# A change to a kernel

A Trainium2 kernel in Tile. Each change is traced through the code before it is run; then its result is given, and at the end why.

## The inputs

From the reference program:

~~~python
D_MODEL = 1024
BATCH = 1
SEQ = 256
DEPTH = 2
DEC_BATCH = 1
DEC_SEQ = 512
PAST_LEN = 128
A_HEADS = 4
A_HEAD_DIM = 128
A_WIDTH = A_HEADS * A_HEAD_DIM
A_CHUNK = 64
B_GROUPS = ((128, 1), (512, 4), (2048, 16))
B_HEADS_PER_GROUP = 4
B_HEADS = B_HEADS_PER_GROUP * len(B_GROUPS)
B_HEAD_DIM = 64
B_WIDTH = B_HEADS * B_HEAD_DIM
B_QBLOCK = 64
C_WIDTH = D_MODEL
CONV_WIDTH = 31
D_FF = 4 * D_MODEL
REL_BUCKETS = 32
REL_MAX_DIST = 1024
AB_IN = 5 * A_WIDTH + 3 * B_WIDTH
AB_OUT = A_WIDTH + B_WIDTH
N_AB = (DEPTH + 1) // 2
N_C = DEPTH // 2
ALPHA = (2 * DEPTH) ** 0.25
BETA = (8 * DEPTH) ** -0.25
LN_EPS = 1e-5
RMS_EPS = 1e-6
NEG_INF = -1e30
kernel_name = 'hybrid_hgrn2_dilated_conformer_encoder'
_drawn_inputs = setup_inputs
def setup_inputs(seed: int = 0) -> dict:
    key = jax.random.key(seed)
    ks = jax.random.split(key, 21)
    def nrm(k, shape, scale):
        return jax.random.normal(k, shape, jnp.float32) * scale
    return {
        'x_prompt': nrm(ks[0], (BATCH, SEQ, D_MODEL), 1.0),
        'x_sample': nrm(ks[1], (DEC_BATCH, DEC_SEQ, D_MODEL), 1.0),
        'rel_bias': nrm(ks[2], (REL_BUCKETS, B_HEADS), 0.5),
        'hgrn_lb': nrm(ks[3], (2, DEPTH + 1, A_WIDTH), 0.5),
        'w_in_ab': nrm(ks[4], (N_AB, D_MODEL, AB_IN), D_MODEL ** -0.5),
        'hgrn_norm': 1.0 + nrm(ks[5], (N_AB, A_WIDTH), 0.05),
        'w_out_ab': nrm(ks[6], (N_AB, AB_OUT, D_MODEL), BETA * AB_OUT ** -0.5),
        'w_in_c': nrm(ks[7], (N_C, D_MODEL, 2 * C_WIDTH), D_MODEL ** -0.5),
        'b_in_c': nrm(ks[8], (N_C, 2 * C_WIDTH), 0.02),
        'dw_c': nrm(ks[9], (N_C, CONV_WIDTH, C_WIDTH), CONV_WIDTH ** -0.5),
        'dw_b_c': nrm(ks[10], (N_C, C_WIDTH), 0.02),
        'cnorm_g': 1.0 + nrm(ks[11], (N_C, C_WIDTH), 0.05),
        'cnorm_b': nrm(ks[12], (N_C, C_WIDTH), 0.02),
        'w_out_c': nrm(ks[13], (N_C, C_WIDTH, D_MODEL), BETA * C_WIDTH ** -0.5),
        'b_out_c': nrm(ks[14], (N_C, D_MODEL), 0.02),
        'ln_mix_g': 1.0 + nrm(ks[15], (DEPTH, D_MODEL), 0.05),
        'ln_mix_b': nrm(ks[16], (DEPTH, D_MODEL), 0.02),
        'mlp_w1': nrm(ks[17], (DEPTH, D_MODEL, D_FF), D_MODEL ** -0.5),
        'mlp_w2': nrm(ks[18], (DEPTH, D_FF, D_MODEL), BETA * D_FF ** -0.5),
        'ln_ffn_g': 1.0 + nrm(ks[19], (DEPTH, D_MODEL), 0.05),
        'ln_ffn_b': nrm(ks[20], (DEPTH, D_MODEL), 0.02),
    }
def setup_inputs(seed=0):
    import zlib
    import numpy as np
    out = dict(_drawn_inputs(seed))
    spreads = {}
    factors = {'rel_bias': 5.792,
     'hgrn_lb': 8.0,
     'hgrn_norm': 7.854,
     'b_in_c': 8.0,
     'dw_b_c': 7.115,
     'cnorm_g': 4.397,
     'cnorm_b': 8.0,
     'b_out_c': 4.076}
    for name, (base, spread) in spreads.items():
        noise = np.random.default_rng([zlib.crc32(name.encode()), seed]).standard_normal(out[name].shape)
        drawn = base * np.exp(spread * noise) if base else spread * noise
        out[name] = __import__('jax').numpy.asarray(drawn.astype(out[name].dtype))
    for name, factor in factors.items():
        out[name] = (out[name] * factor).astype(out[name].dtype)
    return out
~~~

## The kernel

This version passes the check below. Parts that the changes do not touch are left out, as marked.

~~~python
import math
from contextlib import ExitStack
import numpy as np
import concourse.bass as bass
import concourse.tile as tile
from concourse import bacc as _bacc
from concourse import mybir
from concourse.bass_utils import run_bass_kernel_spmd
F32 = mybir.dt.float32
F32R = mybir.dt.float32r
U8 = mybir.dt.uint8
AF = mybir.ActivationFunctionType
ALU = mybir.AluOpType
AX = mybir.AxisListType
PSUM = bass.MemoryType.PSUM
DRAM = bass.MemoryType.DRAM
P = 128
D = 1024
KD = D // P
TS = 512
TP = 256
T = TS + TP
NT = T // P
DFF = 4096
DEPTH = 2
NC = 8
DEFER = 8
EARLY = 4
RAW = 3
WL = 5
WH = 5
BUFS = {"t": 13, "w": 8, "y": 1}
LOW = (500, 500)
HIGH = 3000
# ... lines 35 to 39 left out
FAST = (FAST0, FAST1, FAST2, FAST3)
SLOW = (3, 3, 3, SLOW3)
MIX = (1, 2, 2, 1, 2)
CMIX = (5,)
PT = "s"
NPOS = (0, 2)
FLIP = -1
MARK = 5
WAIT = 7
SYNC = mybir.DependencyInfo(mybir.DependencyClass.Sync, mybir.DependencyReason.DATA)
ORDER = mybir.DependencyInfo(mybir.DependencyClass.NoSync, mybir.DependencyReason.DATA)
BLOCK = (2, 4)
SEL = 44
THIN = 4
BEATS = (2, 2, 2, 3, 2, 2, 3, 2, 2, 1, 1, 2, 0)
LASTBEATS = (5, 4, 2, 3, 3, 3, 3, 3, 3, 2, 2, 3, 0)
ELV = 2
LATE = (-5, -2, -1)
NORM = (60, 60)
PSB = {"g": 3, "s": 3, "c": 2}
ALPHA = (2 * DEPTH) ** 0.25
LN_EPS = 1e-5
RMS_EPS = 1e-6
NEG = -1e30
AW = 512
BW = 768
GROUPS = ((128, 1), (512, 4), (2048, 16))
BUCKETS = 32
MAXDIST = 1024
TAPS = 31
HALO = TAPS // 2
RELW = 383
REP = 32
UPAD = TS + TP + 3 * HALO
UOUT = TS + TP + HALO
SEG = ((0, TS), (TS, TP))
AB = {"g": 8, "e": 1, "at": 1, "qq": 1, "mv": 2, "oa": 4, "ob": 6}
LEVELS = (1, 2, 4, 8, 16, 32, 64)
def _buckets(rel):
    half = BUCKETS // 2
    exact = half // 2
    n = np.abs(rel)
    large = exact + (np.log(np.maximum(n, 1) / exact) / np.log(MAXDIST / exact) * (half - exact)).astype(np.int32)
    large = np.minimum(large, half - 1)
    return np.where(rel > 0, half, 0) + np.where(n < exact, n, large)
def _fm(w):
    n = w.shape[1] // P
    return w.reshape(KD, P, n, P).transpose(2, 1, 0, 3).reshape(n, P, D)
def _bm(w, nf):
    k = w.shape[0] // P
    q = D // nf
    n = w.shape[1] // nf
    return w.reshape(k // q, q, P, n, nf).transpose(0, 3, 2, 1, 4).reshape(k // q, n, P, D)
class Kernel:
    def __init__(self, tc, ins, outs, ctx):
# ... lines 95 to 97 left out
        self.turn = 0
        self.mark = None
        self.flight = []
        self.x = [None, None]
        self.plan = []
        self.ready = {}
# ... lines 104 to 106 left out
    def name(self, s):
        self.n += 1
        return f"{s}_{self.n}"
    def pool(self, ctx, name, bufs, **kw):
        kw.setdefault("reuse_waits", "tile")
        return ctx.enter_context(self.tc.tile_pool(name=name, bufs=bufs, **kw))
    def sb(self, pool, shape, tag, dt=F32, bufs=None):
        kw = {} if bufs is None else {"bufs": bufs}
        return pool.tile(shape, dt, tag=tag, name=self.name(tag), **kw)
    def ps(self, tag):
        if tag == "s" and not self.post:
            self.turn ^= 1
            tag = "sc"[self.turn]
        return self.psum.tile([P, 512], F32, tag=tag, name=self.name(tag), bufs=PSB[tag])
    def split(self, src, hi, lo, eng=None):
        nc = self.nc
        nc.scalar.activation(hi, src, AF.Copy)
        return (eng or nc.vector).tensor_tensor(lo, src, hi.bitcast(F32), ALU.subtract)
    def advance(self, upto):
        nc = self.nc
        while self.issued < min(upto, len(self.plan)):
# ... lines 128 to 131 left out
            kept = self.kept.get(key)
            if kept is not None:
                nc.sync.dma_start(lo.bitcast(F32), kept)
            hi = self.sb(self.wp, [P, D], "wh", F32R, WH)
            if kept is not None:
                nc.scalar.activation(hi, raw, AF.Copy)
            else:
                sub = self.split(raw, hi, lo, nc.gpsimd if self.issued in self.onpool else None)
                if self.issued in self.lnwait:
                    self.after(sub, self.lnlast, SYNC)
                if key in self.again:
                    self.kept[key] = self.dram.tile([P, D], F32, tag="-".join(map(str, key)), name=self.name("kept"))
# ... lines 144 to 146 left out
    def unit(self, key, ahead=3):
        self.advance(self.taken + 1 + ahead)
        k, hi, lo = self.ready.pop(self.taken)
        assert k == key, (k, key)
        self.taken += 1
        return hi, lo
    def gemm_fm(self, key, ahead=3, segs=(0, 1)):
        out = {}
        for _ in self.gemm_blocks(out, key, ahead, segs):
            pass
        return out
    def gemm_blocks(self, out, key, ahead=3, segs=(0, 1)):
        nc = self.nc
        wh, wl = self.unit(key, ahead)
        for s in segs:
# ... lines 162 to 164 left out
            for k in range(KD):
                h = wh[:, k * P : (k + 1) * P]
                l = wl[:, k * P : (k + 1) * P]
                for j, (w, x) in enumerate(((h, xh), (h, xl), (l, xh))):
                    mm = nc.tensor.matmul(p[:, 0:n], w, x[:, k, :], start=k == 0 and j == 0,
                                          stop=k == KD - 1 and j == 2)
                if k % BLOCK[s] == BLOCK[s] - 1 and k < KD - 1:
# ... lines 172 to 174 left out
    def after(self, ins, mark, how=ORDER):
        self.tc.add_manual_dep(ins.ins, mark.ins.name, how, reason="the first products go first")
    def gemm_tm(self, out, lhs, rhs, first=True, last=True):
        nc = self.nc
        n = len(lhs)
        for k in range(n):
            (ah, al), (wh, wl) = lhs[k], rhs[k]
            for j, (a, w) in enumerate(((ah, wh), (ah, wl), (al, wh))):
                nc.tensor.matmul(out, a, w, start=first and k == 0 and j == 0, stop=last and k == n - 1 and j == 2)
    def bcast_load(self, pool, tag, src):
        t = self.sb(pool, [P, D], tag)
        self.nc.gpsimd.dma_start(t, src.partition_broadcast(P))
        return [t[:, 0:512], t[:, 512:D]]
    def new_x(self, segs=(0, 1)):
        for s in segs:
            self.x[s] = [self.sb(self.xp, [P, KD, SEG[s][1]], f"x{s}{n}", F32R) for n in "hl"]
    def xt(self, k, t):
        s, c = (0, t) if t < 4 else (1, t - 4)
        return tuple(a[:, k, c * P : (c + 1) * P] for a in self.x[s])
    def normalize(self, r, g, b, fast, eng, out):
# ... lines 195 to 210 left out
        else:
# ... lines 212 to 215 left out
            for q in range(2):
                nc.vector.tensor_tensor(half[q], half[q], g[q], ALU.mult)
                self.lnlast = eng.tensor_tensor(half[q], half[q], b[q], ALU.add)
        if out is not None:
            for q in range(2):
                nc.sync.dma_start(out[:, q * 512 : (q + 1) * 512], half[q])
    def transpose_split(self, i, r):
        nc = self.nc
        for q in range(2):
            pt = self.ps(PT)
            for c in range(4):
                k = 4 * q + c
                nc.tensor.transpose(pt[:, c * P : (c + 1) * P], r[:, k * P : (k + 1) * P], self.ident)
            v = pt.rearrange("p (c t) -> p c t", c=4)
            s, c = (0, i) if i < 4 else (1, i - 4)
            self.lastsplit = self.split(v, *(a[:, 4 * q : 4 * q + 4, c * P : (c + 1) * P] for a in self.x[s]))
    def accumulate(self, rt, half, p, first):
        dst = rt[:, half * 512 : (half + 1) * 512]
        if first:
            self.nc.vector.scalar_tensor_tensor(dst, dst, ALPHA, p, ALU.mult, ALU.add)
        else:
            self.nc.vector.tensor_tensor(dst, dst, p, ALU.add)
# ... lines 238 to 254 left out
    def plan_units(self):
# ... lines 256 to 266 left out
        for lo, hi in ((0, 3), (3, 5)):
# ... lines 268 to 270 left out
        def up(l, c, js):
            pl.extend((("w1", l, 4 * c + j), i["w1"][l, 4 * c + j]) for j in js)
        def down(l, c):
            pl.extend((("w2", l, c, half, u), i["w2"][l, 2 * c + u, half]) for half in range(2) for u in range(2))
        def pair(l, c):
            pl.extend((("w2", l, c + u // 2, half, u % 2), i["w2"][l, 2 * c + u, half]) for half in range(2)
                      for u in range(4))
        def conv_in(j):
            pl.extend((("c", j, n), i["w_c"][n * KD + j]) for n in range(2))
        def conv_out(half):
            pl.extend((("oc", half, u), i["w_oc"][u, half]) for u in range(4))
# ... lines 282 to 284 left out
        for step in self.steps():
            n0 = len(pl)
            if step[0] == "cin":
                win = True
            if step[2] == (0, 1):
                win = False
            {"up": up, "down": down, "pair": pair, "cin": conv_in, "cout": conv_out}.get(step[0], lambda *_: None)(*step[1])
            if step[2] == (1,) and (step[0] in ("cin", "cout") or step[0] in ("up", "down", "pair") and step[1][0] == 0):
                again = [key for key, _ in pl[n0:]]
                if step[0] in ("up", "pair") and step[1][1] >= THIN:
# ... lines 295 to 300 left out
    def steps(self):
        both, sm, pr = (0, 1), (0,), (1,)
        first = NC - DEFER
        def chain(l, chunks):
            c0, s0 = chunks[0]
            seq = [("up", (l, c0, range(4)), s0)]
            for (c, s), nxt in zip(chunks, chunks[1:] + [None]):
                if nxt:
                    seq.append(("up", (l, nxt[0], range(1)), nxt[1]))
                seq.append(("down", (l, c), s))
                if nxt:
                    seq.append(("up", (l, nxt[0], range(1, 4)), nxt[1]))
            return seq
# ... lines 314 to 317 left out
        def take(n):
            out = pieces[:n]
            del pieces[:n]
            return out
        def ln(n, s, *parts):
            left = list(range(4) if s == sm else range(4, NT))
            seq = [("ln", (n,), s)]
            for k, mid in parts:
                if k:
                    seq.append(("lt", (n, left[:k]), s))
                    del left[:k]
                seq += mid
            return seq
# ... lines 331 to 349 left out
    def load_x(self):
        nc, i = self.nc, self.i
        self.new_x()
        for k in range(KD):
# ... lines 354 to 359 left out
            if k == 0:
                self.advance(1)
            elif k == WAIT:
                self.advance(2)
    def t(self, tag, dt=F32):
        return self.sb(self.ap, [P, T], tag, dt, AB[tag])
    def ab_consts(self):
        nc, i = self.nc, self.i
        cp = self.abc
        self.mask = self.sb(cp, [P, 6, P], "mask", U8)
        mf = self.t("e").rearrange("p (a b) -> p a b", a=6)
        nc.gpsimd.dma_start(mf, i["lmask"])
        nc.vector.tensor_copy(self.mask, mf)
        lbr = self.sb(cp, [P, 2, 3, 4], "lbr")
        nc.gpsimd.dma_start(lbr, i["lbT"])
# ... lines 375 to 378 left out
        nc.vector.tensor_tensor(mx, mx, lbr[:, :, 2, :], ALU.max)
        nc.vector.tensor_tensor(lbr, lbr, mx[:, :, None, :].to_broadcast([P, 2, 3, 4]), ALU.subtract)
        nc.scalar.activation(lbr, lbr, AF.Exp)
        nc.vector.tensor_tensor(mx, lbr[:, :, 0, :], lbr[:, :, 1, :], ALU.add)
# ... lines 383 to 388 left out
    def bias_tables(self):
# ... lines 390 to 398 left out
        nc.gpsimd.memset(rep[BUCKETS:nr], 1.0)
        nc.gpsimd.tensor_copy(rep[0:BUCKETS], rb.unsqueeze(2).to_broadcast([BUCKETS, 12, REP]))
        rows = self.sb(self.ap, [P, 2, T], "qq", bufs=AB["qq"]).rearrange("p a b -> p (a b)")
        self.bt = []
        for g in range(3):
            p = self.ps("s")
            src = oh[:, g, 0:RELW] if g < 2 else oh2[:, 0:RELW]
            mm = nc.tensor.matmul(p[:, 0:RELW], rep[:, 4 * g : 4 * g + 4, :], src, start=True, stop=True)
            self.after(mm, self.mark, SYNC)
            row = rows[:, g * 384 : g * 384 + RELW]
            nc.vector.tensor_copy(row, p[:, 0:RELW])
            dt = self.dram.tile([P, RELW], F32, tag=f"bt{g}", name=f"bt{g}")
# ... lines 411 to 414 left out
            for a in range(P // REP):
                src = bass.AP(tensor=dt.tensor, offset=dt.offset + shift - REP * a,
                              ap=[[RELW - 1, REP], [REP * RELW, 4], [1, w]])
                dst = t[REP * a : REP * (a + 1), 0 : 4 * w].rearrange("p (h c) -> p h c", h=4)
                nc.gpsimd.dma_start(dst, src)
            if g:
                bk = self.t("mv")[:, 0 : 2 * P].rearrange("p (a b) -> p a b", a=2)
                nc.gpsimd.dma_start(bk, i["block"][:, 2 * (g - 1) : 2 * g, :])
                v = t.rearrange("p (s h c) -> p s h c", s=2, h=4)
                nc.gpsimd.tensor_tensor(v[:, 1], v[:, 0], bk[:, 1][:, None, :].to_broadcast([P, 4, P]), ALU.add)
                if g == 2:
                    nc.gpsimd.tensor_tensor(v[:, 0], v[:, 0], bk[:, 0][:, None, :].to_broadcast([P, 4, P]), ALU.add)
            self.bt.append(t)
        sel = self.t("e")[0:SEL]
        nc.gpsimd.dma_start(sel, i["sel"].rearrange("r j p -> r (j p)"))
        self.selr = self.sb(self.ap, [P, 2, T], "qq", F32R, AB["qq"])[0:SEL, 0, :].rearrange("r (j p) -> r j p", j=6)
        nc.gpsimd.tensor_copy(self.selr.rearrange("r j p -> r (j p)"), sel)
    def perm(self, ap2, g, sample):
        r = GROUPS[g][1]
        return ap2.rearrange("p (r i) -> p i r", r=r)
    def nat(self, ap2, g, sample):
        r = GROUPS[g][1]
        return ap2.rearrange("p (i r) -> p i r", r=r)
    def attn_gemm(self, g):
# ... lines 439 to 454 left out
        for k in range(KD):
            h, l = us[k // 4]
            c = slice((k % 4) * 256, (k % 4 + 1) * 256)
            rhs.append((h[:, c], l[:, c]))
        v = [self.t("mv" if g else "oa") for _ in range(2)]
        for t in range(NT):
            p = self.ps("g")
            ts = slice(t * P, (t + 1) * P)
            self.gemm_tm(p[:, 0:256], [self.xt(k, t) for k in range(KD)], rhs)
            dst = v[t // 3][:, (t % 3) * 256 : (t % 3 + 1) * 256]
# ... lines 465 to 468 left out
        if g:
            r = GROUPS[g][1]
            dv = self.dram.tile([T, 256], F32, tag=f"dv{g}", name=f"dv{g}")
# ... lines 472 to 481 left out
    def attn_jobs(self, g):
        if g == 0:
            jobs = []
            for base, n in ((0, TS), (TS, TP)):
                for q in range(64, n - 64, P):
                    jobs.append(("mid", [(base + q, P, [(base + q - 64) // P, (base + q + 64) // P])]))
                jobs.append(("edge", [(base, 64, [base // P]), (base + n - 64, 64, [(base + n) // P - 1])]))
            return jobs
        return [("s" if t < 4 else "p", [(t * P, P, [t]), ((t + 1) * P, P, [t + 1])]) for t in (0, 2, 4)]
    def attention(self, g, qk, v):
        nc = self.nc
        ob = [self.t("ob"), self.t("ob")]
        for n, (kind, tiles) in enumerate(self.attn_jobs(g)):
            self.flight.append(self.attn_job(g, kind, tiles, qk, v, ob, n % 2))
            self.flight = [job for job in self.flight[::FLIP] if next(job, 0)][::FLIP]
        return ob
    def drain(self):
        while self.flight:
            self.flight = [job for job in self.flight[::FLIP] if next(job, 0)][::FLIP]
    def attn_job(self, g, kind, tiles, qk, v, ob, odd):
# ... lines 502 to 509 left out
        for e in range(2):
            ps = self.ps("s")
            hp = slice(64 * e, 64 * e + 64)
            sb = self.t(("e", "at")[e])[:, 0:512] if odd else self.sb(self.at, [P, 512], "sb")
            sbs.append(sb)
            for ti, (q0, _, kts) in enumerate(tiles):
                for hh in range(2):
                    c0 = (2 * ti + hh) * w
                    nc.tensor.matmul(ps[0:rows, c0 : c0 + w], qk[hh][hp, q0 : q0 + rows],
                                     qk[2 + hh][hp, kts[0] * P : kts[0] * P + w], start=True, stop=True)
            if kind == "mid":
                bias = bt.rearrange("p (h c) -> p h c", h=4)[:, e::2, :]
                ov = sb.rearrange("p (h c) -> p h c", h=2)
                nc.vector.tensor_tensor(ov, ps.rearrange("p (h c) -> p h c", h=2), bias, ALU.add)
            elif kind == "edge":
                for ti, b0 in ((0, 64), (1, 0)):
                    bias = bt.rearrange("p (h c) -> p h c", h=4)[0:64, e::2, b0 : b0 + P]
                    cs = slice(ti * 256, ti * 256 + 256)
                    nc.vector.tensor_tensor(sb[0:64, cs].rearrange("p (h c) -> p h c", h=2),
                                            ps[0:64, cs].rearrange("p (h c) -> p h c", h=2), bias, ALU.add)
            else:
                sp = 0 if kind == "s" else 1
                bias = bt.rearrange("p (s h c) -> p s h c", s=2, h=4)[:, sp, e::2, :]
                for ti in range(2):
                    cs = slice(ti * 256, ti * 256 + 256)
                    nc.vector.tensor_tensor(sb[:, cs].rearrange("p (h c) -> p h c", h=2),
                                            ps[:, cs].rearrange("p (h c) -> p h c", h=2), bias, ALU.add)
# ... lines 537 to 542 left out
            for b in range(nb):
                cs = slice(b * w, (b + 1) * w)
                nc.scalar.activation(sb[0:rows, cs], sb[0:rows, cs], AF.Exp, bias=nm[0:rows, b : b + 1],
                                     accum_out=mx[0:rows, b // 2, 1, 2 * (b % 2) + e : 2 * (b % 2) + e + 1])
        yield 1
        for e in range(2):
            sb = sbs[e]
            pt = self.ps("s")
            for b in range(4):
                nc.tensor.transpose(pt[:, b * P : b * P + rows], sb[0:rows, b * P : (b + 1) * P],
                                    self.ident[0:rows, 0:rows])
            ptsb = self.sb(self.at, [P, 512], "pt")
# ... lines 555 to 561 left out
        yield 1
        po = self.ps("s")
        for ti, (q0, _, kts) in enumerate(tiles):
            for hh in range(2):
                for e in range(2):
                    c0 = (2 * ti + hh) * P
                    for n, kt in enumerate(kts):
                        vv = v[kt // 3][:, (kt % 3) * 256 + (2 * hh + e) * 64 :][:, 0:64]
                        b = (2 * ti + hh) * nk + n
                        nc.tensor.matmul(po[64 * e : 64 * e + 64, c0 : c0 + rows], vv,
                                         pts[e][:, b * P : b * P + rows], start=n == 0, stop=n == len(kts) - 1)
        for hh in range(2):
            if g == 0:
                for ti, (q0, _, kts) in enumerate(tiles):
                    c0 = (2 * ti + hh) * P
                    nc.vector.tensor_copy(ob[hh][:, q0 : q0 + rows], po[:, c0 : c0 + rows])
            else:
                q0 = tiles[0][0]
# ... lines 580 to 584 left out
                dst = ob[hh][:, s0 : s0 + sl].rearrange("p (i r) -> p r i", r=r)[:, r0 : r0 + nr, :]
                src = po.rearrange("p (t h c) -> p t h c", t=2, h=2)[:, :, hh, :]
                if ln <= P:
                    per = P // ln
# ... lines 589 to 604 left out
    def cross_group(self, obs):
        nc = self.nc
        scratch = self.t("e")
        stt = scratch[:, 0:144].rearrange("p (t g k h) -> p t g k h", t=NT, g=3, k=2)
        nc.gpsimd.dma_start(stt.rearrange("p t g k h -> p t (g k h)"),
                            self.scr.rearrange("(t p) g k -> p t (g k)", p=P))
        m = lambda g: stt[:, :, g, 0, :]
        d = lambda g: stt[:, :, g, 1, :]
        mx = scratch[:, 144:168].rearrange("p (t h) -> p t h", t=NT)
        z = scratch[:, 168:192].rearrange("p (t h) -> p t h", t=NT)
        c = scratch[:, 192:264].rearrange("p (t g h) -> p t g h", t=NT, g=3)
        nc.vector.tensor_tensor(mx, m(0), m(1), ALU.max)
        nc.vector.tensor_tensor(mx, mx, m(2), ALU.max)
        for g in range(3):
            nc.vector.tensor_tensor(c[:, :, g, :], m(g), mx, ALU.subtract)
        nc.scalar.activation(c, c, AF.Exp)
        for g in range(3):
            nc.vector.tensor_tensor(d(g), d(g), c[:, :, g, :], ALU.mult)
        nc.vector.tensor_tensor(z, d(0), d(1), ALU.add)
        nc.vector.tensor_tensor(z, z, d(2), ALU.add)
        nc.vector.reciprocal(z, z)
        for g in range(3):
            nc.vector.tensor_tensor(c[:, :, g, :], c[:, :, g, :], z, ALU.mult)
        hl = scratch[:, 264 : 264 + NT * SEL].rearrange("p (t r) -> p t r", t=NT)
        nc.gpsimd.memset(hl, 0.0)
        cv = c.rearrange("p t g h -> p t (g h)")
        self.split(cv, hl[:, :, 0:12].bitcast(F32R), hl[:, :, SEL - 12 : SEL].bitcast(F32R))
        yield 1
        rows = self.t("mv", F32R)[0:SEL]
        for lo, hi in ((0, 4), (4, 6)):
            pr = self.ps("s")
            for t in range(lo, hi):
                nc.tensor.transpose(pr[0:SEL, (t - lo) * P : (t - lo + 1) * P], hl[:, t], self.ident)
            nc.scalar.activation(rows[:, lo * P : hi * P], pr[0:SEL, 0 : (hi - lo) * P], AF.Copy)
        yield 1
        for j in range(6):
            for c0, w in ((0, TS), (TS, TP)):
                pb = self.ps("s")
                nc.tensor.matmul(pb[:, 0:w], self.selr[:, j, :], rows[:, c0 : c0 + w], start=True, stop=True)
                o = obs[j // 2][j % 2][:, c0 : c0 + w]
                nc.vector.tensor_tensor(o, o, pb[:, 0:w], ALU.mult)
            yield 1
    def v_gemm(self, side):
        nc = self.nc
        us = [self.unit(("va", u), 0) for u in range(4)]
        rhs = []
        for k in range(KD):
            h, l = us[k // 2]
            c = slice((k % 2) * 512, (k % 2 + 1) * 512)
            rhs.append((h[:, c], l[:, c]))
        v = [self.sb(self.rp, [P, D], "r") for _ in range(3)]
        for t in range(NT):
            p = self.ps("g")
            ts = slice(t * P, (t + 1) * P)
            xs = [self.xt(k, t) for k in range(KD)]
            for n, k in enumerate(range(KD)):
                self.gemm_tm(p, xs[k : k + 1], rhs[k : k + 1], k == 0, k == KD - 1)
                if n % 4 == 3:
                    next(side, 0)
            dst = v[t // 2][:, (t % 2) * 512 : (t % 2 + 1) * 512]
            if t % 2:
                nc.vector.tensor_copy(dst, p)
            else:
                nc.scalar.activation(dst, p, AF.Copy)
        return v
    def hgrn_gemm(self, h, res):
        nc = self.nc
        segs = ((0, 0, TS), (1, TS, TP))
        pq = {}
        yield from self.gemm_blocks(pq, ("a", h, 0))
        qs = self.t("g")
        for s, c0, w in segs:
            cs = slice(c0, c0 + w)
            nc.scalar.activation(qs[:, cs], pq[s][:, 0:w], AF.Sigmoid)
            nc.vector.tensor_tensor(qs[:, cs], qs[:, cs], pq[s][:, 0:w], ALU.mult)
        yield 1
        ks, fs = [], []
        for d in range(2):
            pz = {}
            yield from self.gemm_blocks(pz, ("a", h, 1 + d))
            f, k = self.t("g"), self.t("g")
            for s, c0, w in segs:
                cs = slice(c0, c0 + w)
                nc.scalar.activation(f[:, cs], pz[s][:, 0:w], AF.Sigmoid)
                nc.scalar.activation(k[:, cs], pz[s][:, 0:w], AF.Sigmoid, scale=-1.0)
            nc.gpsimd.tensor_scalar(f, f, self.omlb[:, d, h : h + 1], self.lb[:, d, h : h + 1], ALU.mult, ALU.add)
            nc.vector.tensor_scalar_mul(k, k, self.omlb[:, d, h : h + 1])
            fs.append(f)
            ks.append(k)
            yield 1
        pg = {}
        yield from self.gemm_blocks(pg, ("a", h, 3))
        gs = self.t("oa")
        for s, c0, w in segs:
            cs = slice(c0, c0 + w)
            nc.scalar.activation(gs[:, cs], pg[s][:, 0:w], AF.Sigmoid)
            nc.vector.scalar_tensor_tensor(gs[:, cs], pg[s][:, 0:w], self.gn[:, h : h + 1], gs[:, cs], ALU.mult,
                                           ALU.mult)
        yield 1
        res[:] = [qs, ks, fs, gs]
    def hgrn(self, h, qs, ks, fs, gs, v):
        nc = self.nc
        vt = lambda c: v[c // 2][:, (c % 2) * 512 + h * P : (c % 2) * 512 + (h + 1) * P]
        segs = ((0, 4), (4, 6))
        kd = self.t("mv")
        nc.gpsimd.tensor_tensor(kd, ks[0], ks[1], ALU.add)
        qq = self.sb(self.ap, [P, 2, T], "qq", bufs=AB["qq"])
        qp = [qq[:, 1, :], qq[:, 0, :]]
        for d in range(2):
            nc.vector.tensor_tensor(qp[d], qs, fs[d], ALU.mult)
        yield 1
        at = self.t("at")
        atv = at.rearrange("p (c t) -> p c t", t=P)
        nc.gpsimd.memset(at, 0.0)
        sv = lambda ap, s: ap.rearrange("p (n two s) -> p n two s", two=2, s=s)
        tot = list(fs)
        def advance(s, d):
            eng = nc.vector if d == 0 else nc.gpsimd
            n = T // (2 * s)
            tv = tot[d].rearrange("p (n two) -> p n two", two=2)
            qh, kh = 1 - d, d
            qv, kv = sv(qp[d], s)[:, :, qh, :], sv(ks[d], s)[:, :, kh, :]
            eng.tensor_tensor(qv, qv, tv[:, :, kh : kh + 1].to_broadcast([P, n, s]), ALU.mult)
            eng.tensor_tensor(kv, kv, tv[:, :, qh : qh + 1].to_broadcast([P, n, s]), ALU.mult)
            nxt = tv[:, :, 0] if s < 32 else self.sb(self.small, [P, n], f"tot{s}", bufs=2)
            eng.tensor_tensor(nxt, tv[:, :, 0], tv[:, :, 1], ALU.mult)
            tot[d] = nxt
        ptop = []
        for li, s in enumerate(LEVELS):
            low = s < 16
            if low:
                kc = self.t("e" if s == ELV else "mv")
                for d in range(2):
                    nc.scalar.activation(sv(kc, s)[:, :, d, :], sv(ks[d], s)[:, :, d, :], AF.Copy)
            for seg, (lo, hi) in enumerate(segs):
                if s == 1:
                    ptop.append(self.ps("s"))
                pl = ptop[seg]
                for c in range(lo, hi):
                    cc = slice(c * P, (c + 1) * P)
                    po = pl[:, (c - lo) * P : (c - lo + 1) * P]
                    if s == 1:
                        rhs = bass.AP(tensor=qq.tensor, offset=qq.offset + c * P,
                                      ap=[qq.ap[0], [2 * s, P // (2 * s)], [T + s, 2], [1, s]])
                        nc.tensor.matmul(po, kc[:, cc], rhs, start=True, stop=True)
                        continue
                    if low:
                        for b in range(P // 32):
                            rr = slice(32 * b, 32 * b + 32)
                            rhs = bass.AP(tensor=qq.tensor, offset=qq.offset + c * P + 32 * b,
                                          ap=[qq.ap[0], [2 * s, 16 // s], [T + s, 2], [1, s]])
                            nc.tensor.matmul(po[rr, rr], kc[:, cc][:, rr], rhs, start=True, stop=True)
                        continue
                    for d in range(2):
                        qh = 1 - d
                        if s == 16:
                            for b in range(4):
                                rr = slice(32 * b, 32 * b + 32)
                                tt = slice(32 * b + 16 * qh, 32 * b + 16 * qh + 16)
                                nc.tensor.matmul(po[rr, tt], ks[d][:, cc][:, rr], qp[d][:, cc][:, tt],
                                                 start=True, stop=True)
                        else:
                            for b in range(P // (2 * s)):
                                rr = slice(2 * s * b + s * d, 2 * s * b + s * d + s)
                                tt = slice(2 * s * b + s * qh, 2 * s * b + s * qh + s)
                                nc.tensor.matmul(po[rr, tt], ks[d][:, cc][:, rr], qp[d][:, cc][:, tt],
                                                 start=True, stop=True)
                if low or s == 64:
                    m = self.mask[:, min(li, 4), :][:, None, :].to_broadcast([P, hi - lo, P])
                    nc.vector.copy_predicated(atv[:, lo:hi, :], m,
                                              pl[:, 0 : (hi - lo) * P].rearrange("p (c t) -> p c t", t=P))
            for d in range(2):
                advance(s, d)
            yield 1
            if s == 1:
                for seg, (lo, hi) in enumerate(segs):
                    for c in range(lo, hi):
                        po = ptop[seg][:, (c - lo) * P : (c - lo + 1) * P]
                        for b in range(P // 32):
                            rr, cc = slice(32 * b, 32 * b + 32), slice(c * P + 32 * b, c * P + 32 * b + 32)
                            nc.tensor.matmul(po[rr, rr], kd[:, cc], qs[:, cc], start=True, stop=True)
                    m = self.mask[:, 5, :][:, None, :].to_broadcast([P, hi - lo, P])
                    nc.vector.copy_predicated(atv[:, lo:hi, :], m,
                                              ptop[seg][:, 0 : (hi - lo) * P].rearrange("p (c t) -> p c t", t=P))
                yield 1
        need = ((0, 1, 2, 4), (3, 2, 1, 5))
        states = []
        for d in range(2):
            pk = self.ps("s")
            for j, c in enumerate(need[d]):
                nc.tensor.transpose(pk[:, j * P : (j + 1) * P], ks[d][:, c * P : (c + 1) * P], self.ident)
            kt = self.sb(self.at, [P, 4, P], "sb")
            nc.scalar.activation(kt.rearrange("p a b -> p (a b)"), pk, AF.Copy)
            pv = self.ps("s")
            for j, c in enumerate(need[d]):
                nc.tensor.matmul(pv[:, j * P : (j + 1) * P], kt[:, j, :], vt(c), start=True, stop=True)
            st = self.sb(self.at, [P, 4, P], "pt")
            nc.vector.tensor_copy(st[:, 0, :], pv[:, 0:P])
            nc.vector.tensor_copy(st[:, 3, :], pv[:, 3 * P : 4 * P])
            for j in (1, 2):
                c = need[d][j]
                nc.vector.scalar_tensor_tensor(st[:, j, :], st[:, j - 1, :], tot[d][:, c : c + 1],
                                               pv[:, j * P : (j + 1) * P], ALU.mult, ALU.add)
            states.append(st)
            yield 1
        src = ({1: 0, 2: 1, 3: 2, 5: 3}, {2: 0, 1: 1, 0: 2, 4: 3})
        po = [self.ps("s"), self.ps("s")]
        sq = self.t("e")
        for seg, (lo, hi) in enumerate(segs):
            for c in range(lo, hi):
                cc = slice(c * P, (c + 1) * P)
                mm = [(at[:, cc], vt(c))]
                for d in range(2):
                    if c in src[d]:
                        mm.append((qp[d][:, cc], states[d][:, src[d][c], :]))
                for n, (l, r) in enumerate(mm):
                    nc.tensor.matmul(po[seg][:, (c - lo) * P : (c - lo + 1) * P], l, r, start=n == 0,
                                     stop=n == len(mm) - 1)
            nc.scalar.activation(sq[:, lo * P : hi * P], po[seg][:, 0 : (hi - lo) * P], AF.Square)
        yield 1
        rs = self.sb(self.small, [P, NT], "rms")
        nc.vector.tensor_reduce(rs, sq.rearrange("p (c t) -> p c t", t=P), axis=AX.X, op=ALU.add)
        nc.scalar.activation(rs, rs, AF.Sqrt, bias=self.rms_eps, scale=1.0 / P)
        nc.vector.reciprocal(rs, rs)
        on = self.t("e")
        onv = on.rearrange("p (c t) -> p c t", t=P)
        o = gs
        for seg, (lo, hi) in enumerate(segs):
            w = (hi - lo) * P
            cs = slice(lo * P, hi * P)
            nc.vector.tensor_tensor(onv[:, lo:hi, :], po[seg][:, 0:w].rearrange("p (c t) -> p c t", t=P),
                                    rs[:, lo:hi].unsqueeze(2).to_broadcast([P, hi - lo, P]), ALU.mult)
            pt = self.ps("s")
            for c in range(lo, hi):
                nc.tensor.transpose(pt[:, (c - lo) * P : (c - lo + 1) * P], onv[:, c, :], self.ident)
            nc.vector.tensor_tensor(o[:, cs], pt[:, 0:w], gs[:, cs], ALU.mult)
        yield 1
    def ab_layer(self):
        nc = self.nc
        with ExitStack() as ctx:
            self.ap = self.pool(ctx, "ab", 1)
            self.at = self.pool(ctx, "attn", 2)
            self.abc = self.pool(ctx, "abc", 1)
            self.scr = self.dram.tile([T, 3, 8], F32, tag="scr", name="scr")
            self.load_x()
            self.bias_tables()
            obs = []
            for g in range(3):
                qk, v = self.attn_gemm(g)
                obs.append(self.attention(g, qk, v))
            self.drain()
            side = self.cross_group(obs)
            next(side)
            self.ab_consts()
            v = self.v_gemm(side)
            for _ in side:
                pass
            heads = [[] for _ in range(4)]
            for _ in self.hgrn_gemm(0, heads[0]):
                pass
            for h in range(4):
                fill = self.hgrn_gemm(h + 1, heads[h + 1]) if h < 3 else self.out_first(obs)
                for beat, _ in zip(BEATS if h < 3 else LASTBEATS, self.hgrn(h, *heads[h], v)):
                    for _ in range(beat):
                        next(fill, 0)
                for _ in fill:
                    pass
            self.out_second([heads[h][3] for h in range(4)])
            g, b = [], []
            for n, (lst, tag) in enumerate(((g, "sb"), (b, "pt"))):
                for q in range(2):
                    lst.append(self.sb(self.at, [P, 512], tag))
                    nc.gpsimd.dma_start(lst[q], self.i["ln0"][n, q * 512 : (q + 1) * 512].partition_broadcast(P))
            self.lnp = {0: (g, b)}
            for s in range(2):
                self.do_ln(0, (s,))
                self.do_lt(0, range(4) if s == 0 else range(4, NT), (s,))
    def out_first(self, obs):
        nc = self.nc
        self.new_x()
        self.hl = []
        src = [obs[j // 2][j % 2] for j in range(6)]
        self.r, self.part = [], []
        for t in range(3):
            rt = self.sb(self.rp, [P, D], "r")
            nc.scalar.dma_start(rt, self.i["x"][t * P : (t + 1) * P, :])
            self.r.append(rt)
            self.part.append([rt[:, q * 512 : (q + 1) * 512] for q in range(2)])
        for k in range(KD):
            self.hl.append([(self.x[s][0][:, k, :], self.x[s][1][:, k, :]) for s in range(2)])
        for k in range(6):
            for s, (c0, w) in enumerate(SEG):
                self.split(src[k][:, c0 : c0 + w], *self.hl[k][s])
        for t in range(3, NT):
            self.part.append([self.t("ob")[:, 0:512] for _ in range(2)])
            for q in range(2):
                nc.scalar.dma_start(self.part[t][q], self.i["x"][t * P : (t + 1) * P, q * 512 : (q + 1) * 512])
        for half in range(2):
            rhs = self.cols([self.unit(("oab", half, u), 2) for u in range(3)])
            for t in range(NT):
                p = self.ps("g")
                yield from self.out_blocks(p, t, range(6), rhs)
                dst = self.part[t][half]
                nc.vector.scalar_tensor_tensor(dst, dst, ALPHA, p, ALU.mult, ALU.add)
                yield 1
    def out_blocks(self, p, t, ks, rhs):
        s, c = (0, t) if t < 4 else (1, t - 4)
        for n, k in enumerate(ks):
            ah, al = (a[:, c * P : (c + 1) * P] for a in self.hl[k][s])
            wh, wl = rhs[n]
            for j, (a, w) in enumerate(((ah, wh), (ah, wl), (al, wh))):
                self.nc.tensor.matmul(p, a, w, start=n == 0 and j == 0, stop=n == len(ks) - 1 and j == 2)
            if n % 2 and n < len(ks) - 1:
                yield 1
# ... lines 919 to 936 left out
    def cols(self, us):
        return [(h[:, q * 512 : (q + 1) * 512], l[:, q * 512 : (q + 1) * 512]) for h, l in us for q in range(2)]
    def seg(self, s, dt=F32, tag="t"):
        return self.sb(self.ap, [P, SEG[s][1]], f"{tag}{s}", dt, BUFS[tag])
    def do_ln(self, n, segs):
        nc = self.nc
        if n not in self.lnp:
            self.lnp[n] = [self.bcast_load(self.lp, t, self.i[f"ln{n}"][q]) for q, t in enumerate(("lg", "lb"))]
        g, b = self.lnp[n]
        tiles = [t for t in range(NT) if int(t >= 4) in segs]
        for t in tiles:
            out = self.o["y"][t * P : (t + 1) * P, :] if n == 3 else None
            self.normalize(self.r[t], g, b, t in FAST[n], nc.gpsimd if t < SLOW[n] else nc.vector, out)
    def do_lt(self, n, tiles, segs):
        if tiles and tiles[0] in (0, 4):
            self.new_x(segs)
        for t in tiles:
            self.transpose_split(t, self.r[t])
        if n == 1 and tiles[-1] in (3, NT - 1):
            for t in range(4) if tiles[-1] == 3 else range(4, NT):
                for q in range(2):
                    rq = self.r[t][:, q * 512 : (q + 1) * 512]
                    self.after(self.nc.vector.scalar_tensor_tensor(rq, rq, ALPHA, self.bo[q], ALU.mult, ALU.add),
                               self.lastsplit)
    def do_up(self, l, c, js, segs):
        nc = self.nc
        for j in js:
            ps = self.gemm_fm(("w1", l, 4 * c + j), segs=segs)
            for s in segs:
                w = SEG[s][1]
                rl = self.seg(s)[:, 0:w]
                tag = "w" if l == 0 and segs == (1,) and c % 2 == 0 else "t"
                hi, lo = self.seg(s, F32R, tag)[:, 0:w], self.seg(s, F32R, tag)[:, 0:w]
                nc.scalar.activation(rl, ps[s][:, 0:w], AF.Relu)
                nc.scalar.activation(hi, rl, AF.Square)
# ... lines 972 to 978 left out
        def one(t, half, rhs):
            s, q = (0, t) if t < 4 else (1, t - 4)
            p = self.ps("s")
            self.gemm_tm(p, [(hi[:, q * P : (q + 1) * P], lo[:, q * P : (q + 1) * P]) for hi, lo in h[s]], rhs)
            self.accumulate(self.r[t], half, p, c == 0)
# ... lines 984 to 994 left out
    def do_pair(self, l, c, segs):
# ... lines 996 to 998 left out
        for half in range(2):
            ps = [self.ps("s") for _ in tiles]
            for u in range(4):
                w = self.cols([self.unit(("w2", l, c + u // 2, half, u % 2), 3)])
                for q, p in enumerate(ps):
                    for k in range(2):
                        hi, lo = (a[:, q * P : (q + 1) * P] for a in h[2 * u + k])
                        for j, (x, y) in enumerate(((hi, w[k][0]), (hi, w[k][1]), (lo, w[k][0]))):
                            self.nc.tensor.matmul(p, x, y, start=u == 0 and k == 0 and j == 0,
                                                  stop=u == 3 and k == 1 and j == 2)
            for t, p in zip(tiles, ps):
                self.accumulate(self.r[t], half, p, c == 0)
    def do_cin(self, j, segs):
# ... lines 1012 to 1015 left out
        pg = self.gemm_fm(("c", j, 1), segs=segs)[s]
        u = self.seg(s)
        sg = self.seg(s)[:, 0:w]
        with self.tc.high_priority(HIGH):
            nc.scalar.activation(sg, pg[:, 0:w], AF.Sigmoid, bias=vec[:, j, 32:33])
# ... lines 1021 to 1028 left out
    def conv_tile(self, j, s, u):
        nc, vec = self.nc, self.vec
        w = SEG[s][1]
        acc = self.ps("c")[:, 0:w]
        wt = self.seg(s, tag="w")
        taps = sorted(range(TAPS), key=lambda t: (t == HALO + 1) - (t == HALO))
        for t in taps:
            o = t - HALO
            lo, hi = max(0, -o), min(w, w - o)
            dst, src = acc[:, lo:hi], u[:, lo + o : hi + o]
            tap = vec[:, j, t : t + 1]
            if o == 0:
                nc.vector.tensor_scalar(dst, src, tap, vec[:, j, 33:34], ALU.mult, ALU.add)
            elif o == 1:
                nc.vector.scalar_tensor_tensor(wt[:, lo:hi], src, tap, dst, ALU.mult, ALU.add)
                nc.vector.tensor_copy(wt[:, hi:w], acc[:, hi:w])
# ... lines 1045 to 1049 left out
        else:
            t = self.seg(s, tag="y") if j == 1 else self.ssum[s]
            nc.vector.tensor_tensor(t, self.ssum[s], wt, ALU.add)
            self.ssum[s] = t
        self.ws[s].append(wt)
    def do_center(self, segs):
# ... lines 1056 to 1059 left out
        mean = self.ps("c")[:, 0:w]
        nc.tensor.matmul(mean, self.dinv, self.ssum[s], start=True, stop=True)
        acc = [None, None]
        for j in range(KD):
            wt = self.ws[s][j]
            nc.vector.tensor_tensor(wt, wt, mean, ALU.subtract)
            sq = self.seg(s)
            nc.scalar.activation(sq, wt, AF.Square)
            q = j % 2
            if acc[q] is None:
                acc[q] = sq
            else:
                (nc.gpsimd, nc.vector)[q].tensor_tensor(acc[q], acc[q], sq, ALU.add)
        self.sq[s] = acc
    def do_norm(self, segs):
# ... lines 1075 to 1080 left out
        for c in range(n):
            for q in range(2):
                nc.tensor.matmul(p1[:, c : c + 1], acc[q][:, c * P : (c + 1) * P], self.ones[:, 0:1], start=q == 0,
                                 stop=q == 1)
        sd = self.sb(self.small, [P, 4], "csd")[:, 0:n]
        rs = self.sb(self.small, [P, 4], "crs")[:, 0:n]
        nc.scalar.activation(sd, p1[:, 0:n], AF.Sqrt, bias=self.ln_eps, scale=1.0 / D)
        nc.vector.reciprocal(rs, sd)
        dg = self.seg(s)
        nc.vector.tensor_tensor(dg.rearrange("p (c t) -> p c t", t=P), self.ident[:, None, :].to_broadcast([P, n, P]),
                                rs.unsqueeze(2).to_broadcast([P, n, P]), ALU.mult)
        rb = self.ps("c")[:, 0:w]
        nc.tensor.matmul(rb, self.ones, dg, start=True, stop=True)
        self.new_x((s,))
        with self.tc.high_priority(-NORM[s]):
            self.channel_silu(s, rb)
    def channel_silu(self, s, rb):
        nc, vec = self.nc, self.vec
        for j in range(KD):
            wt = self.ws[s][j]
            nc.vector.scalar_tensor_tensor(wt, wt, vec[:, j, 34:35], rb, ALU.mult, ALU.mult)
            sg = self.seg(s)
            nc.scalar.activation(sg, wt, AF.Sigmoid, bias=vec[:, j, 35:36])
            nc.vector.scalar_tensor_tensor(wt, wt, vec[:, j, 35:36], sg, ALU.add, ALU.mult)
            self.split(wt, self.x[s][0][:, j, :], self.x[s][1][:, j, :])
    def do_cout(self, half, segs):
        (s,) = segs
        if s == 0 and half == 0:
            return self.cout_pairs(half)
        rhs = self.cols([self.unit(("oc", half, u), 1) for u in range(4)])
        for t in range(4) if s == 0 else range(4, NT):
            p = self.ps("s")
            self.gemm_tm(p, [self.xt(k, t) for k in range(KD)], rhs)
            self.accumulate(self.r[t], half, p, False)
    def cout_pairs(self, half):
        units = [self.unit(("oc", half, u), 1) for u in range(4)]
        for lo in (0, 2):
            ps = [self.ps("s") for _ in range(2)]
            for u in range(4):
                rhs = self.cols([units[u]])
                for q, p in enumerate(ps):
                    self.gemm_tm(p, [self.xt(2 * u + k, lo + q) for k in range(2)], rhs, u == 0, u == 3)
            for q, p in enumerate(ps):
                self.accumulate(self.r[lo + q], half, p, False)
    def main(self):
        self.setup()
        self.plan_units()
        self.psum = self.pool(self.ctx, "psum", 1, space=PSUM)
        self.ab_layer()
        self.post = True
        with ExitStack() as ctx:
            self.ap = self.pool(ctx, "post", 1)
            self.lp = self.pool(ctx, "lnp", 1)
            self.hs, self.pend = {}, []
            self.ssum, self.ws, self.sq = [None, None], [[], []], [None, None]
            self.vec = self.sb(self.lp, [P, KD, 37], "vec")
            self.nc.gpsimd.dma_start(self.vec, self.i["vecC"])
# ... lines 1138 to 1142 left out
def build(tc, ins, outs):
    with ExitStack() as ctx:
        Kernel(tc, ins, outs, ctx).main()
def layout(x_prompt, x_sample, rel_bias, hgrn_lb, w_in_ab, hgrn_norm, w_out_ab, w_in_c, b_in_c, dw_c, dw_b_c, cnorm_g,
# ... lines 1147 to 1172 left out
    for n, ln in enumerate((128, 64, 32, 16)):
        block[:, n, :] = np.where(idx[:, None] // ln == idx[None, :] // ln, 0.0, NEG)
    lmask = np.zeros((P, 6, P), np.float32)
    for n, s in enumerate((1, 2, 4, 8)):
        lmask[:, n, :] = (idx[:, None] // (2 * s) == idx[None, :] // (2 * s)) & (idx[:, None] // s != idx[None, :] // s)
    lmask[:, 4, :] = idx[:, None] // 16 != idx[None, :] // 16
    lmask[:, 5, :] = idx[:, None] == idx[None, :]
    sel = np.zeros((SEL, 6, P), np.float32)
    for j in range(6):
# ... lines 1182 to 1184 left out
    vec = np.concatenate([
        a["dw_c"][0].T, a["b_in_c"][0].reshape(2, D).T, a["dw_b_c"][0][:, None], a["cnorm_g"][0][:, None],
        a["cnorm_b"][0][:, None], np.zeros((D, 1), np.float32)], 1)
    out = {
        "x": x,
# ... lines 1190 to 1215 left out
def kernel(**inputs):
    arrays = layout(**inputs)
    nc = _bacc.Bacc("TRN2", target_bir_lowering=False, num_devices=1)
    ins = {k: nc.dram_tensor(k, v.shape, mybir.dt.from_np(v.dtype), kind="ExternalInput").ap()
           for k, v in arrays.items()}
    outs = {"y": nc.dram_tensor("y", (T, D), F32, kind="ExternalOutput").ap()}
    with tile.TileContext(nc) as tc:
        build(tc, ins, outs)
    r = run_bass_kernel_spmd(nc, [arrays], core_ids=[0])
    y = np.asarray(r.results[0]["y"])
    return y[None, TS:], y[None, :TS]
~~~

## The check

Each version is built for the chip and then run in the instruction-level simulator with its race detector on. The run must end, and the outputs must be finite and agree with the reference within bounds. A version can fail by a data race, a semaphore race, a deadlock, NaN or inf, wrong values, a read of memory that it has not written, or a refusal by the build. The simulator fills memory that was never written with NaN and refuses most reads of bytes that still belong to an earlier tile. Tile gives a tile its slot at its first write; tiles of one tag take their slots in the order in which the code first writes them, while other ready work may be reordered; a deadlock over slots is found when the kernel is built.

## Change 1, to the kernel above

~~~diff
--- before.py
+++ after.py
@@ -730,6 +730,13 @@
             eng.tensor_tensor(nxt, tv[:, :, 0], tv[:, :, 1], ALU.mult)
             tot[d] = nxt
         ptop = []
+        def diag(n, seg, lo, hi):
+            pv = ptop[seg][:, 0 : (hi - lo) * P].rearrange("p (c t) -> p c t", t=P)
+            for b in range(P // 32):
+                rr = slice(32 * b, 32 * b + 32)
+                nc.vector.copy_predicated(atv[rr, lo:hi, rr],
+                                          self.mask[rr, n, rr][:, None, :].to_broadcast([32, hi - lo, 32]),
+                                          pv[rr, :, rr])
         for li, s in enumerate(LEVELS):
             low = s < 16
             if low:
@@ -743,11 +750,6 @@
                 for c in range(lo, hi):
                     cc = slice(c * P, (c + 1) * P)
                     po = pl[:, (c - lo) * P : (c - lo + 1) * P]
-                    if s == 1:
-                        rhs = bass.AP(tensor=qq.tensor, offset=qq.offset + c * P,
-                                      ap=[qq.ap[0], [2 * s, P // (2 * s)], [T + s, 2], [1, s]])
-                        nc.tensor.matmul(po, kc[:, cc], rhs, start=True, stop=True)
-                        continue
                     if low:
                         for b in range(P // 32):
                             rr = slice(32 * b, 32 * b + 32)
@@ -769,8 +771,10 @@
                                 tt = slice(2 * s * b + s * qh, 2 * s * b + s * qh + s)
                                 nc.tensor.matmul(po[rr, tt], ks[d][:, cc][:, rr], qp[d][:, cc][:, tt],
                                                  start=True, stop=True)
-                if low or s == 64:
-                    m = self.mask[:, min(li, 4), :][:, None, :].to_broadcast([P, hi - lo, P])
+                if low:
+                    diag(li, seg, lo, hi)
+                elif s == 64:
+                    m = self.mask[:, 4, :][:, None, :].to_broadcast([P, hi - lo, P])
                     nc.vector.copy_predicated(atv[:, lo:hi, :], m,
                                               pl[:, 0 : (hi - lo) * P].rearrange("p (c t) -> p c t", t=P))
             for d in range(2):
@@ -783,9 +787,7 @@
                         for b in range(P // 32):
                             rr, cc = slice(32 * b, 32 * b + 32), slice(c * P + 32 * b, c * P + 32 * b + 32)
                             nc.tensor.matmul(po[rr, rr], kd[:, cc], qs[:, cc], start=True, stop=True)
-                    m = self.mask[:, 5, :][:, None, :].to_broadcast([P, hi - lo, P])
-                    nc.vector.copy_predicated(atv[:, lo:hi, :], m,
-                                              ptop[seg][:, 0 : (hi - lo) * P].rearrange("p (c t) -> p c t", t=P))
+                    diag(5, seg, lo, hi)
                 yield 1
         need = ((0, 1, 2, 4), (3, 2, 1, 5))
         states = []
~~~

### Trace

1. The diff, hunk by hunk, all inside `hgrn`.
- Hunk 1 adds `diag(n, seg, lo, hi)`: four `copy_predicated` calls on VectorE, with output `atv[rr, lo:hi, rr]` (SBUF, tag "at"), mask `self.mask[rr, n, rr]` (U8) and data `pv[rr, :, rr]` from `ptop[seg]` (PSUM, tags "s" and "c").
- Hunk 2 removes the s == 1 matmul that wrote the whole 128×128 block `po`. Level 1 now falls into the `if low:` branch with 32×32 blocks.
- Hunk 3: low levels call `diag(li, ...)`; level 64 keeps the full-width copy with mask 4.
- Hunk 4: the diagonal pass calls `diag(5, ...)` in place of the full-width copy.

2. The s == 1 matmul in the low branch. The right operand is `ap=[qq.ap[0], [2 * s, 16 // s], [T + s, 2], [1, s]]`, that is [2,16], [769,2], [1,1]: 32 columns, matching `po[rr, rr]`. The offset is c·128 + 32b. For c=0, b=0 it reads elements 0, 769, 2, 771, up to 30 and 799. For c=2, b=1 it starts at 288. For c=5, b=3 it starts at 736, and the last element is 736+30+769 = 1535, the final element of the 1536-wide row of `qq`. Even tokens come from `qq[:, 0, :]` and odd tokens from `qq[:, 1, :]`, as in the removed pattern [2,64], [769,2], [1,1]. Both halves are written by `nc.vector.tensor_tensor(qp[d], qs, fs[d], ALU.mult)`. In bounds, with the same token parity.

3. The left operand `kc[:, cc][:, rr]` is 128×32. At s=1 the two `AF.Copy` activations over `sv(kc, s)[:, :, d, :]` fill even and odd columns, so all 768 are written. Outputs start at partitions 0, 32, 64, 96, the four column tile positions. Each matmul is `start=True, stop=True`, so it overwrites and nothing accumulates.

4. Are the values of the low levels preserved? Mask n is `idx // (2s) == idx // (2s)` and `idx // s != idx // s` for s = 1, 2, 4, 8. A true entry needs both indices in one group of at most 16, which lies inside a 32×32 diagonal block. Mask 5 is the identity, also inside. The four slices `rr` therefore cover every true entry, and `li` = 0..3 equals the old `min(li, 4)`. The entries of `at` outside the blocks stay at the `memset(at, 0.0)` value until level 64.

5. What does `diag` read in PSUM? At s=1, `pv[rr, :, rr]` for b = 0..3 and c−lo = 0..3 (segment 0) or 0..1 (segment 1) is exactly the set of `po[rr, rr]` blocks just written. The diagonal pass and levels 2, 4, 8 rewrite those same blocks first. These reads touch only bytes written under this tile.

6. Are the `diag` operands legal? Output, mask and data all start at partition 32b: 0, 32, 64, 96. One tensor input is in PSUM, which the Trainium skill's page PSUM — Partial Sum Buffer allows at most. The SBUF operands, mask and `atv`, start on the same partition, so the start-partition comparison that the skill's page VectorE: DVE Perf Modes describes for `CopyPredicated` passes, and no instruction has two SBUF inputs in different quadrants. Shapes are [32, hi−lo, 32] on all three. The VectorE neighbours include the `advance(s, 0)` products on `qp[0]` and `ks[0]`, which touch neither `at` nor `ptop`.

7. Which waits went with the removed matmul? It was the first write of each `ptop` tile and so took the slot. The first write is now the b=0 matmul of chunk `lo`. The number and order of `self.ps("s")` calls are unchanged, the first writes keep their order, and the last read of each `ptop` tile is still the copy at s == 64, so no new slot cycle is likely. Reads of `ptop` by `diag` and the later rewrites are dependencies on one tile that Tile tracks.

8. The removed matmul was also the only instruction that wrote all 128×128 elements of each `po`. The read that remains at s == 64 is `pl[:, 0 : (hi - lo) * P]`, every partition and every column. Does the union of the remaining writes cover it? Count in 32×32 blocks (row block, column block), 16 per chunk.

9. Levels 1, 2, 4, 8 and the diagonal pass write (0,0), (1,1), (2,2), (3,3). Level 16 writes `po[rr, tt]` with `rr` = 32b..32b+32 and `tt` = 32b+16..32b+32 for d=0, then 32b..32b+16 for d=1. These lie in the same four blocks again. Running total: 4.

10. Level 32, b = 0, 1. For d=0, qh=1: rows 0:32 × columns 32:64, then rows 64:96 × columns 96:128, blocks (0,1) and (2,3). For d=1, qh=0: rows 32:64 × columns 0:32, then rows 96:128 × columns 64:96, blocks (1,0) and (3,2). Running total: 8.

11. Level 64, b = 0 only. For d=0: rows 0:64 × columns 64:128, blocks (0,2), (0,3), (1,2), (1,3). For d=1: rows 64:128 × columns 0:64, blocks (2,0), (2,1), (3,0), (3,1). Running total: 16, with no block counted twice. The loop `for c in range(lo, hi)` does this for chunks 0..3 and 4..5 before the copy of that segment. The full read at level 64 meets no byte of an earlier tile, so the suspicion of step 8 closes on the count.

12. Are the values under mask 4 (`idx // 16 != idx // 16`) still right? In the off-diagonal blocks they come from levels 32 and 64. In the diagonal blocks the selected 16×16 corners come from level 16, which overwrote both column halves. Does a later `start=True` disturb them? The skill's page PSUM — Partial Sum Buffer states that such a matmul clears the written-bits, not the data. No selected entry was ever the level 1 product, since every block was rewritten afterwards in the old code too.

13. The `yield` count is unchanged, so `BEATS` and `LASTBEATS` pair as before. No SBUF or PSUM tile is added. The lines that load `lmask` and fill `self.mask` are printed; parts of the rest of `ab_consts` are left out and not needed here.

14. Weighing. The change drops the full write of `ptop`, and narrows every early read to the blocks that are written. The riskiest access is the full-width read of `pl` at s == 64; it is closed by `nc.tensor.matmul(po[rr, tt], ks[d][:, cc][:, rr], qp[d][:, cc][:, tt], start=True, stop=True)` at levels 32 and 64, which with the diagonal blocks fills all 16 blocks. The residual risk is a refusal of the partition-sliced `copy_predicated`, whose operands meet the stated rules. The forecast is a pass.

Verdict before the run: it passes the check (chance of passing: 88 in 100).

### Result

The version passed the check. It also gave the right result on a Trainium2 chip.

## Why change 1 passed

A near version read memory that it had not written, or went out of bounds:

~~~text
RuntimeError: Attempt to read data for psum tensor s_387_2677 (id: 135) accessed memory that's potentially conflicting with
  - s_335_2271 (line 120, 
~~~

From that version to this one:

~~~diff
--- before.py
+++ after.py
@@ -731,4 +731,11 @@
             tot[d] = nxt
         ptop = []
+        def diag(n, seg, lo, hi):
+            pv = ptop[seg][:, 0 : (hi - lo) * P].rearrange("p (c t) -> p c t", t=P)
+            for b in range(P // 32):
+                rr = slice(32 * b, 32 * b + 32)
+                nc.vector.copy_predicated(atv[rr, lo:hi, rr],
+                                          self.mask[rr, n, rr][:, None, :].to_broadcast([32, hi - lo, 32]),
+                                          pv[rr, :, rr])
         for li, s in enumerate(LEVELS):
             low = s < 16
@@ -765,6 +772,8 @@
                                 nc.tensor.matmul(po[rr, tt], ks[d][:, cc][:, rr], qp[d][:, cc][:, tt],
                                                  start=True, stop=True)
-                if low or s == 64:
-                    m = self.mask[:, min(li, 4), :][:, None, :].to_broadcast([P, hi - lo, P])
+                if low:
+                    diag(li, seg, lo, hi)
+                elif s == 64:
+                    m = self.mask[:, 4, :][:, None, :].to_broadcast([P, hi - lo, P])
                     nc.vector.copy_predicated(atv[:, lo:hi, :], m,
                                               pl[:, 0 : (hi - lo) * P].rearrange("p (c t) -> p c t", t=P))
@@ -779,7 +788,5 @@
                             rr, cc = slice(32 * b, 32 * b + 32), slice(c * P + 32 * b, c * P + 32 * b + 32)
                             nc.tensor.matmul(po[rr, rr], kd[:, cc], qs[:, cc], start=True, stop=True)
-                    m = self.mask[:, 5, :][:, None, :].to_broadcast([P, hi - lo, P])
-                    nc.vector.copy_predicated(atv[:, lo:hi, :], m,
-                                              ptop[seg][:, 0 : (hi - lo) * P].rearrange("p (c t) -> p c t", t=P))
+                    diag(5, seg, lo, hi)
                 yield 1
         need = ((0, 1, 2, 4), (3, 2, 1, 5))
~~~

Removing the `s == 1` matmul removes the only write that filled a whole 128×128 `po` early. The low levels then write 4 of the 16 blocks of 32×32 per chunk, `po[rr, rr]`. In the original kernel that matmul protected the full-width reads `pl[:, 0 : (hi - lo) * P]`.

The near version kept those reads at the low levels and after the diagonal pass. Its first one, at level 1, covers 12 blocks per chunk not yet written under the new tile. The check refuses most reads of bytes that still belong to an earlier tile, a predicated copy's among them, whatever the mask selects. The message fits: a read of PSUM tensor `s_387_2677` conflicts with `s_335_2271`, an earlier tile of tag "s". The part of the message shown names no instruction, but the lines that differ change only reads of `ptop` tiles, so the tensor read is one of them.

This version narrows those reads to `pv[rr, :, rr]` through `diag(li, seg, lo, hi)` and `diag(5, seg, lo, hi)`, exactly the written blocks. Masks 0 to 3 and 5 are true only inside them, so the values stand. The full read left at `s == 64` is covered by 4 + 4 + 8 = 16 blocks.

No chip run of the near version is shown; its masks exclude the stale blocks, so harm there is unlikely.

The trace in hindsight. The forecast was right. Step 5 decided it: `diag` reads "only bytes written under this tile", which is the property the near version lacked. Steps 8 to 11 closed the remaining full read at level 64, and the count of 4, 8 and 16 blocks holds on recount, as does the last element 1535 in step 2. The result settles the doubt of step 14: the partition-sliced `copy_predicated` builds, passes and gave the right result on the chip. Step 4 takes `idx` to count the positions 0 to 127, though its definition is in left-out lines; the right result bears that out.

To carry over. When a change removes or narrows the matmul that first fills a PSUM tile, list each later read of that tile and count, block by block, that writes under the same tile cover the read's whole access pattern. A predicated copy's data is checked on all the bytes it addresses, not only on those its mask selects.
